# A change to a kernel

A Trainium2 kernel in Tile. Each change is traced through the code before it is run; then its result is given, and at the end why.

## The inputs

From the reference program:

~~~python
D_MODEL = 1024
BATCH = 1
SEQ = 512
DEPTH = 1
DEC_BATCH = 1
DEC_SEQ = 512
PAST_LEN = 128
A_HEADS = 8
A_HEAD_DIM = 64
A_WIDTH = A_HEADS * A_HEAD_DIM
DECAY_LORA = 64
ICLR_LORA = 64
GATE_LORA = 160
GN_EPS = 64e-5
B_HEADS = 8
Q_RANK = 256
KV_RANK = 128
QK_NOPE = 64
QK_ROPE = 32
V_DIM = 64
B_WIDTH = B_HEADS * V_DIM
ROPE_THETA = 10000.0
Q_BLOCK = 128
D_FF = ((8 * D_MODEL // 3 + 255) // 256) * 256
RMS_EPS = 1e-6
SHIFT_WIDTH = 3 * A_WIDTH + 2 * DECAY_LORA + 2 * ICLR_LORA + GATE_LORA
IN_SPLITS = (2 * D_MODEL, SHIFT_WIDTH, Q_RANK, KV_RANK, QK_ROPE)
N_IN = sum(IN_SPLITS)
A_SPLITS = (A_WIDTH, A_WIDTH, A_WIDTH, DECAY_LORA, DECAY_LORA, ICLR_LORA, ICLR_LORA, GATE_LORA)
kernel_name = "hybrid_rwkv7_mla_gated_encoder"
_drawn_inputs = setup_inputs
def setup_inputs(seed: int = 0) -> dict:
    key = jax.random.key(seed)
    ks = jax.random.split(key, 32)
    f32 = jnp.float32
    def nrm(k, shape, scale):
        return jax.random.normal(k, shape, f32) * scale
    return {
        "x_prompt": nrm(ks[0], (BATCH, SEQ, D_MODEL), 1.0),
        "x_sample": nrm(ks[1], (DEC_BATCH, DEC_SEQ, D_MODEL), 1.0),
        "norm_mix_g": 1.0 + nrm(ks[2], (DEPTH, D_MODEL), 0.02),
        "w_in": nrm(ks[3], (DEPTH, D_MODEL, N_IN), D_MODEL ** -0.5),
        "shift_mu": 0.3 + nrm(ks[4], (DEPTH, 2, SHIFT_WIDTH), 0.1),
        "decay_w2": nrm(ks[5], (DEPTH, 2, DECAY_LORA, A_WIDTH), 0.1 * DECAY_LORA ** -0.5),
        "decay_w0": nrm(ks[6], (DEPTH, 2, A_WIDTH), 1.0),
        "iclr_a2": nrm(ks[7], (DEPTH, 2, ICLR_LORA, A_WIDTH), 0.1 * ICLR_LORA ** -0.5),
        "iclr_a0": nrm(ks[8], (DEPTH, 2, A_WIDTH), 0.5),
        "gate_g2": nrm(ks[9], (DEPTH, GATE_LORA, A_WIDTH), GATE_LORA ** -0.5),
        "k_k": 0.85 + nrm(ks[10], (DEPTH, A_WIDTH), 0.05),
        "k_a": 1.0 + nrm(ks[11], (DEPTH, A_WIDTH), 0.05),
        "r_k": nrm(ks[12], (DEPTH, A_HEADS, A_HEAD_DIM), 0.1),
        "gn_g": 1.0 + nrm(ks[13], (DEPTH, A_WIDTH), 0.02),
        "gn_b": nrm(ks[14], (DEPTH, A_WIDTH), 0.02),
        "w_oa": nrm(ks[15], (DEPTH, A_WIDTH, D_MODEL), A_WIDTH ** -0.5),
        "q_norm_g": 1.0 + nrm(ks[16], (DEPTH, Q_RANK), 0.02),
        "w_uq": nrm(ks[17], (DEPTH, Q_RANK, B_HEADS * (QK_NOPE + QK_ROPE)), Q_RANK ** -0.5),
        "kv_norm_g": 1.0 + nrm(ks[18], (DEPTH, KV_RANK), 0.02),
        "w_ukv": nrm(ks[19], (DEPTH, KV_RANK, B_HEADS * (QK_NOPE + V_DIM)), KV_RANK ** -0.5),
        "w_ob": nrm(ks[20], (DEPTH, B_WIDTH, D_MODEL), B_WIDTH ** -0.5),
        "w_out": nrm(ks[21], (DEPTH, D_MODEL, D_MODEL), D_MODEL ** -0.5),
        "norm_ffn_g": 1.0 + nrm(ks[22], (DEPTH, D_MODEL), 0.02),
        "w_gu": nrm(ks[23], (DEPTH, D_MODEL, 2 * D_FF), D_MODEL ** -0.5),
        "w_down": nrm(ks[24], (DEPTH, D_FF, D_MODEL), D_FF ** -0.5),
        "final_norm_g": 1.0 + nrm(ks[25], (D_MODEL,), 0.02),
    }
def setup_inputs(seed=0):
    import zlib
    import numpy as np
    out = dict(_drawn_inputs(seed))
    spreads = {}
    factors = {'norm_mix_g': 4.338,
     'decay_w2': 8.0,
     'iclr_a2': 6.636,
     'k_k': 31.681,
     'gn_g': 119.031,
     'gn_b': 125.605,
     'q_norm_g': 8.0,
     'kv_norm_g': 8.0,
     'norm_ffn_g': 15.726,
     'final_norm_g': 22.095}
    for name, (base, spread) in spreads.items():
        noise = np.random.default_rng([zlib.crc32(name.encode()), seed]).standard_normal(out[name].shape)
        drawn = base * np.exp(spread * noise) if base else spread * noise
        out[name] = __import__('jax').numpy.asarray(drawn.astype(out[name].dtype))
    for name, factor in factors.items():
        out[name] = (out[name] * factor).astype(out[name].dtype)
    return out
~~~

## The kernel

This version passes the check below. Parts that the changes do not touch are left out, as marked.

~~~python
import math
from contextlib import ExitStack
import numpy as np
import concourse.bass as bass
import concourse.tile as tile
from concourse import mybir
from concourse._compat import with_exitstack
F32 = mybir.dt.float32
F32R = mybir.dt.float32r
AF = mybir.ActivationFunctionType
ALU = mybir.AluOpType
AX = mybir.AxisListType
PSUM = bass.MemoryType.PSUM
DRAM = bass.MemoryType.DRAM
P = 128
NB = 2
S = 512
D = 1024
KD = D // P
FF = 2816
NFF = FF // P
CH = 64
NCH = S // CH
NPAIR = 4
KAPPA = math.exp(-0.5)
RMS_EPS = 1e-6
GN_EPS = 64e-5
QSCALE = 96 ** -0.5
C_GMIX, C_GFFN, C_MU0, C_MU1, C_KK, C_KA, C_RK, C_GNG, C_GNB, C_W0, C_A0, C_QG, C_KVG = (
    0, 8, 16, 32, 48, 52, 56, 60, 64, 68, 76, 84, 86)
NCOL = 87
NF = 4
NST = 1
PSTAG = ("mg", 2)
ALAG = 2
NSTART = 27
L1, L2, L3 = 0.8, 0.7, 0.9
TL = 42
SLACK = 1.4
SLS = 1.4
PB = (4, 1)
PCE = lambda nc: nc.gpsimd
PRE = lambda nc: nc.vector
QLE = lambda nc: nc.vector
NT = 2
NBLK = 6
GD = 2
TCARGS = dict(schedule_with_timeline_sim=True)
LSPLIT = lambda nc: ((nc.gpsimd, 0, 16),)
T_W, T_A, T_G, T_X, T_R, T_K, T_V = 0, 1, 2, 3, 4, 8, 12
@with_exitstack
def trunk(ctx, tc, outs, x, w_in, w2, g2, w_uq, w_ukk, w_ukv, w_oab, w_out, w_gu, w_down,
# ... lines 53 to 55 left out
    def pool(stack, name, bufs=1, **kw):
        return stack.enter_context(tc.tile_pool(name=name, bufs=bufs, reuse_waits="tile", **kw))
    def ppool(stack, name, bufs=1):
        return stack.enter_context(tc.tile_pool(name=name, bufs=bufs, space=PSUM, reuse_waits="tile"))
    pe = {"cost": 0.0, "now": 0.0, "pin": False}
    def pin(ins, cost):
        if pe["pin"]:
            tc.keep_in_program_order(ins)
        pe["cost"] += cost
    def mm(out, lhsT, rhs, start=True, stop=True, **kw):
        n = math.prod(rhs.shape[1:]) * (1 if rhs.dtype == F32R else 4) / 2400
        pin(nc.tensor.matmul(out, lhsT, rhs, start=start, stop=stop, **kw), n if out.shape[0] > 64 else n / 2)
    def tr4(ps, src):
        for t in range(4):
            pin(nc.tensor.transpose(ps[:, t * P:(t + 1) * P], src(t), idn), P / 1200)
    def split(hi, lo, src, eng=None):
        nc.scalar.copy(hi, src)
        (eng or nc.vector).tensor_sub(lo, src, hi)
    def mm3(out, whi, wlo, xhi, xlo, start=True, stop=True, **kw):
        mm(out, whi, xhi, start=start, stop=False, **kw)
        yield 0
        mm(out, whi, xlo, start=False, stop=False, **kw)
        yield 0
        mm(out, wlo, xhi, start=False, stop=stop, **kw)
        yield 0
    const = pool(ctx, "const")
    dram = pool(ctx, "dram", space=DRAM)
    col = const.tile([P, NCOL], F32, name="col")
    nc.sync.dma_start(col, cols)
    idn = const.tile([P, P], F32, name="idn")
    nc.sync.dma_start(idn, ident)
    def cc(i, n=1, rows=slice(0, P)):
        return col[rows, i:i + n]
    c0 = const.tile([P, 16], F32, name="c0")
    half = const.tile([P, 16], F32, name="half")
    oka = const.tile([P, 4], F32, name="oka")
# ... lines 92 to 95 left out
    ones = const.tile([P, 1], F32, name="ones")
    nc.gpsimd.memset(ones, 1.0)
    mhalf = const.tile([P, 16], F32, name="mhalf")
    nc.gpsimd.memset(mhalf, -0.5)
    rwkv_in = [[dram.tile([P, 8, S], F32, name=f"rwkv_in{b}{p}") for p in range(NPAIR)] for b in range(NB)]
    gate_d = [[dram.tile([P, 2, S], F32, name=f"gate_d{b}{j}") for j in range(KD)] for b in range(NB)]
    o_d = [[dram.tile([P, S], F32, name=f"o_d{b}{p}") for p in range(NPAIR)] for b in range(NB)]
    y_d = [[dram.tile([P, S], F32, name=f"y_d{b}{p}") for p in range(NPAIR)] for b in range(NB)]
    def rstd_cols(dst, ss, n, scale, eps):
        nc.vector.tensor_scalar(dst, ss, scale, eps, op0=ALU.mult, op1=ALU.add)
        nc.gpsimd.tensor_tensor(dst, dst, mhalf[:, :n], op=ALU.pow)
    def row_stats(pp, sq, nh, name):
        ps = pp.tile([P, 512], F32, tag="mg", name=f"ss_{name}")
        sel = blk2sb if nh == 2 else ones
        for t in range(4):
            mm(ps[:, t * nh:(t + 1) * nh], sq[:, t * P:(t + 1) * P], sel)
        return ps[:, :4 * nh]
    def bcast_rows(sp, pp, rn, nh, name, rbtag):
        rb = sp.tile([P, S], F32, tag=rbtag[0], bufs=rbtag[1], name=f"rb_{name}")
        rb = rb.rearrange("p (t h c) -> p t h c", t=4, h=nh)
        nc.scalar.copy(rb, rn.rearrange("p (t h) -> p t h", t=4).unsqueeze(3).to_broadcast([P, 4, nh, P // nh]))
        ps = pp.tile([P, 512], F32, tag="mg", name=f"rbp_{name}")
        tr4(ps, lambda t: rb[:, t].rearrange("p h c -> p (h c)"))
        return ps
# ... lines 120 to 148 left out
    msk = cp.tile([P, P], F32, name="msk")
    nc.sync.dma_start(msk, mask2)
    rst = cp.tile([P, S], F32, name="rst")
    nc.sync.dma_start(rst, reset)
    b64 = cp.tile([P, P], F32, name="b64")
    nc.sync.dma_start(b64, blk64)
    blk2sb = cp.tile([P, 2], F32, name="blk2sb")
# ... lines 156 to 158 left out
    def pf(name):
        return psf.tile([P, S], F32, tag="f", bufs=NF, name=name)
    def mg(name):
        return psf.tile([P, S], F32, tag="mg", bufs=2, name=name)
    class _MG:
        def tile(self, shape, dt, tag=None, name=None):
            return mg(name)
    class _PS:
        def tile(self, shape, dt, tag=None, name=None):
            return psf.tile([P, S], F32, tag=PSTAG[0], bufs=PSTAG[1], name=name)
    class _PF:
        def tile(self, shape, dt, tag=None, name=None):
            return pf(name)
    e_d = [dram.tile([32, CH, CH], F32, name=f"e_d{i}") for i in range(2)]
    nt_d = [dram.tile([32, CH, CH], F32, name=f"nt_d{i}") for i in range(2)]
    bo_d = [[dram.tile([P, S], F32, name=f"bo_d{b}{p}") for p in range(NPAIR)] for b in range(NB)]
    mla_d = [dram.tile([P, 3, S], F32, name=f"mla_d{b}") for b in range(NB)]
    kr_d = [dram.tile([64, S], F32, name=f"kr_d{b}") for b in range(NB)]
# ... lines 177 to 180 left out
    h_hi = [hp.tile([P, KD, S], F32R, name=f"h_hi{b}") for b in range(NB)]
    h_lo = [hp.tile([P, KD, S], F32R, name=f"h_lo{b}") for b in range(NB)]
    wp = pool(hst, "w1", side="right")
    def norm_T(t, xt, sp, newps, gcol, hi, lo, name):
        ss = sp.tile([P, 1], F32, tag="nss", bufs=4, name=f"nss_{name}{t}")
        ht = sp.tile([P, D], F32, tag="nh", bufs=2, name=f"nh_{name}{t}")
# ... lines 187 to 189 left out
        ts = slice(t * P, (t + 1) * P)
        for g in range(2):
# ... lines 192 to 194 left out
            sc = sp.tile([P, 4, P], F32, tag="nsc", bufs=2, name=f"nsc_{name}{t}{g}")
# ... lines 196 to 199 left out
    def proj(ti, name):
        res = [pf(f"pj_{name}{b}") for b in range(NB)]
        wt = []
        for q in range(2):
            raw = wp.tile([P, 4 * P], F32, tag="wraw", bufs=2, name=f"wraw_{name}{q}")
            nc.sync.dma_start(raw, w_in[ti][:, q * 512:(q + 1) * 512])
            hi = wp.tile([P, 4 * P], F32R, tag="whi", bufs=2, name=f"whi_{name}{q}")
            lo = wp.tile([P, 4 * P], F32R, tag="wlo", bufs=2, name=f"wlo_{name}{q}")
# ... lines 208 to 216 left out
    def sh(name):
        return wp.tile([P, S], F32, tag="sh", bufs=2, name=name)
    def shifted(out, ps, ti, rows=slice(0, P)):
        nc.scalar.activation(out[rows], ps[rows], AF.Copy, scale=c0[rows, ti:ti + 1])
        nc.vector.scalar_tensor_tensor(out=out[rows, 1:S], in0=ps[rows, 0:S - 1], scalar=cc(C_MU0 + ti, 1, rows),
                                       in1=out[rows, 1:S], op0=ALU.mult, op1=ALU.add)
        nc.vector.scalar_tensor_tensor(out=out[rows, 0:S - 1], in0=ps[rows, 1:S], scalar=cc(C_MU1 + ti, 1, rows),
                                       in1=out[rows, 0:S - 1], op0=ALU.mult, op1=ALU.add)
    def rkv_tiles(p):
        for i, ti in enumerate((T_R, T_K, T_V)):
            for b, ps in enumerate((yield from proj(7 + 3 * p + i, f"rkv{p}{i}"))):
                t = sh(f"shr{p}{i}{b}")
                shifted(t, ps, ti + p)
                nc.sync.dma_start(rwkv_in[b][p][:, i], t)
    def gate_tile(j, e):
        for b, ps in enumerate((yield from proj(19 + 2 * j + e, f"gt{j}{e}"))):
            t = sh(f"gtt{j}{e}{b}")
            nc.scalar.activation(t, ps, AF.Tanh, scale=0.5)
            nc.sync.dma_start(gate_d[b][j][:, e], t)
    def mla_tiles():
        for i in range(3):
            for b, ps in enumerate((yield from proj(i, f"mla{i}"))):
                t = sh(f"mla{i}{b}")
                nc.scalar.copy(t, ps)
                nc.sync.dma_start(mla_d[b][:, i], t)
    with ExitStack() as s0:
        xp = pool(s0, "xp")
        xts = []
        for b in range(NB):
            xt = []
            for t in range(4):
                xtile = xp.tile([P, D], F32, tag="x", bufs=8, name=f"x{b}{t}")
# ... lines 249 to 254 left out
    def lora_phase():
        with ExitStack() as sl:
            lp = pool(sl, "lora")
            lw = [[lp.tile([P, S], F32R, name=f"lw{b}{i}") for i in range(2)] for b in range(NB)]
            la = [[lp.tile([P, S], F32R, name=f"la{b}{i}") for i in range(2)] for b in range(NB)]
            lg = [[lp.tile([P, S], F32R, name=f"lg{b}{i}") for i in range(2)] for b in range(NB)]
            lx = [[lp.tile([P, S], F32R, name=f"lx{b}{i}") for i in range(2)] for b in range(NB)]
            tosb = lp.tile([64, S], F32, name="tosb")
# ... lines 263 to 292 left out
            w2hi = lp.tile([P, 4, S], F32R, name="w2hi")
            w2lo = lp.tile([P, 4, S], F32R, name="w2lo")
            g2hi = lp.tile([P, 2, S], F32R, name="g2hi")
            g2lo = lp.tile([P, 2, S], F32R, name="g2lo")
            for i in range(4):
                t = lp.tile([P, S], F32, tag="raw", bufs=2, name=f"w2raw{i}")
                nc.sync.dma_start(t, w2[i])
                split(w2hi[:, i], w2lo[:, i], t)
            for i in range(2):
                t = lp.tile([P, S], F32, tag="raw", bufs=2, name=f"g2raw{i}")
                nc.sync.dma_start(t, g2[i])
                split(g2hi[:, i], g2lo[:, i], t)
            for p in range(NPAIR):
                for b in range(NB):
                    sl_p = slice(p * P, (p + 1) * P)
                    for i in range(4):
# ... lines 309 to 311 left out
                        t = lp.tile([P, S], F32, tag="lut", bufs=4, name=f"lut{b}{p}{i}")
# ... lines 313 to 321 left out
                    t = lp.tile([P, S], F32, tag="lut", bufs=4, name=f"lugt{b}{p}")
# ... lines 323 to 327 left out
    def attn_norms(ap, b):
        def nsq(nm):
            return ap.tile([P, S], F32, tag="nsq", bufs=1, name=nm)
        def normed(i0, n, gcol, dsts, nm):
            pq = ap.tile([P, n, S], F32, tag="pq", name=f"pq{nm}")
            nc.sync.dma_start(pq, mla_d[b][:, i0:i0 + n])
            rn = ap.tile([P, 8], F32, tag="rn", bufs=2, name=f"rn{nm}")
            for i in range(n):
                sq = nsq(f"sq{nm}{i}")
                nc.scalar.activation(sq, pq[:, i], AF.Square)
                yield 10 if i == 0 else 1.5
                ps = pf(f"ss_{nm}{i}")
                for t in range(4):
                    mm(ps[:, t:t + 1], sq[:, t * P:(t + 1) * P], ones)
                nc.scalar.copy(rn[:, i * 4:i * 4 + 4], ps[:, :4])
            if n == 2:
                nc.vector.tensor_add(rn[:, :4], rn[:, :4], rn[:, 4:])
            rstd_cols(rn[:, :4], rn[:, :4], 4, 1.0 / (n * P), RMS_EPS)
            yield 4
            rb = bcast_rows(ap, _PF(), rn[:, :4], 1, nm, ("qf", 1))
            for i in range(n):
                t = nsq(f"nf{nm}{i}")
                nc.vector.scalar_tensor_tensor(out=t, in0=pq[:, i], scalar=cc(gcol + i), in1=rb,
                                               op0=ALU.mult, op1=ALU.mult)
                split(*dsts[i], t)
            yield 1
        qn = [[ap.tile([P, S], F32R, tag=f"qn{i}{j}", name=f"qn{b}{i}{j}") for j in range(2)] for i in range(2)]
        yield from normed(0, 2, C_QG, qn, f"q{b}")
        kvn = [ap.tile([P, S], F32R, tag=f"kvn{j}", name=f"kvn{b}{j}") for j in range(2)]
        yield from normed(2, 1, C_KVG, [kvn], f"k{b}")
        return qn, kvn
    def attn_v(ap, b, kvn):
        wv = ap.tile([P, S], F32, tag="pr", bufs=ALAG + 1, name=f"wv{b}")
        nc.sync.dma_start(wv, w_ukv)
        wvh = ap.tile([P, S], F32R, tag="qh", bufs=2, name=f"wvh{b}")
        wvl = ap.tile([P, S], F32R, tag="ql", bufs=2, name=f"wvl{b}")
        split(wvh, wvl, wv)
        vt = ap.tile([P, 4, S], F32, tag="vt", name=f"vt{b}")
# ... lines 366 to 371 left out
        kr = ap.tile([64, S], F32, tag="pr", bufs=ALAG + 1, name=f"kr{b}")
        nc.sync.dma_start(kr, kr_d[b])
        kt = [[ap.tile([P, S], F32R, tag=f"kt{e}{j}", name=f"kt{b}{e}{j}") for j in range(2)] for e in range(2)]
# ... lines 375 to 379 left out
    def attn_k(ap, b, p, kvn):
        wk = ap.tile([P, P], F32, tag="wk", bufs=2, name=f"wk{b}{p}")
        nc.sync.dma_start(wk, w_ukk[p])
        wkh = ap.tile([P, P], F32R, tag="wkh", bufs=2, name=f"wkh{b}{p}")
        wkl = ap.tile([P, P], F32R, tag="wkl", bufs=2, name=f"wkl{b}{p}")
        split(wkh, wkl, wk)
        ps = pf(f"kps{b}{p}")
        yield from mm3(ps, wkh, wkl, kvn[0], kvn[1])
        return ps
    def attn_kt(kt, ps):
        for e in range(2):
            rows = slice(0, 64) if e == 0 else slice(64, 128)
            nc.scalar.copy(kt[e][0][rows], ps[rows])
            nc.vector.tensor_sub(kt[e][1][rows], ps[rows], kt[e][0][rows])
    def attn_q(ap, b, hd, qn, tab):
        wq = ap.tile([P, 2 * P], F32, tag="wq", bufs=2, name=f"wq{b}{hd}")
        nc.sync.dma_start(wq, w_uq[hd])
        wqh = ap.tile([P, 2 * P], F32R, tag="wqh", bufs=2, name=f"wqh{b}{hd}")
        wql = ap.tile([P, 2 * P], F32R, tag="wql", bufs=2, name=f"wql{b}{hd}")
        split(wqh, wql, wq, QLE(nc))
        ps = pf(f"qps{b}{hd}")
# ... lines 401 to 403 left out
        qf = ap.tile([P, S], F32, tag="qf", bufs=1, name=f"qf{b}{hd}")
        nc.vector.tensor_mul(qf, ps, tab[hd % 2])
        qh = ap.tile([P, S], F32R, tag="qh", bufs=2, name=f"qh{b}{hd}")
        ql = ap.tile([P, S], F32R, tag="ql", bufs=2, name=f"ql{b}{hd}")
        split(qh, ql, qf, QLE(nc))
        return qh, ql, pe["now"] + pe["cost"] + 2.6
    def attention(ap, tab):
        pending = []
        def finish():
# ... lines 413 to 428 left out
            ob = ap.tile([P, S], F32, tag="pr", bufs=ALAG + 1, name=f"ob{b}{p}")
# ... lines 430 to 432 left out
        for b in range(NB):
# ... lines 434 to 438 left out
            for hd in range(8):
                qh, ql, at = q
                e = hd % 2
                if e == 0:
                    pT = [ap.tile([P, 4, S], F32, tag="pT", bufs=2, name=f"pT{b}{hd + i}") for i in range(2)]
                for qb in range(4):
# ... lines 445 to 448 left out
                    mx = ap.tile([P, 4], F32, tag="mx", bufs=4, name=f"mx{b}{hd}{qb}")
                    nc.vector.reduce_max(mx[:, 0:1], sc, axis=AX.X)
                    nc.vector.tensor_scalar_mul(mx[:, 1:2], mx[:, 0:1], -QSCALE)
                    pr = ap.tile([P, S], F32, tag="pr", bufs=ALAG + 1, name=f"pr{b}{hd}{qb}")
# ... lines 453 to 477 left out
    zf = rp.tile([P, S], F32, tag="tmp", bufs=NT, name="zf")
    nc.gpsimd.memset(zf, 0.0)
    zr = rp.tile([P, P], mybir.dt.bfloat16, tag="zr", name="zr")
# ... lines 481 to 484 left out
    NI = 2
    HA, HB = slice(0, 64), slice(64, 128)
    Q = [slice(i * 32, i * 32 + 32) for i in range(4)]
    def tr_halves(name, src, dsts):
        ps = mg(name)
        tr4(ps, lambda t: src[:, t * P:(t + 1) * P])
        for dst, h in dsts:
            d2 = dst.rearrange("p (t o) k -> p o t k", o=2)
            for o in range(2):
                nc.scalar.copy(d2[:, o], ps[o * 64:(o + 1) * 64].rearrange("p (t c) -> p t c", t=4)[:, :, h * 64:(h + 1) * 64])
    class Unit:
        count = 0
        def __init__(self, b, p):
            self.b, self.p, self.nm = b, p, f"{b}{p}"
            self.par = Unit.count % 2
            Unit.count += 1
        def tmp(self, name):
            return rp.tile([P, S], F32, tag="tmp", bufs=NT, name=f"{name}{self.nm}")
        def prep(self, free):
            b, p, nm, tmp = self.b, self.p, self.nm, self.tmp
            kra, krb, arb, bka, bkb = [], [], [], [], []
            x3 = rp.tile([P, 3, S], F32, tag="rkv", bufs=1, name=f"rkv{nm}")
# ... lines 507 to 515 left out
            rn = rp.tile([P, 8], F32, tag="rn", bufs=2, name=f"rn{nm}")
# ... lines 517 to 520 left out
            nkk = rp.tile([P, S], F32, tag="nkk", bufs=1, name=f"nkk{nm}")
# ... lines 522 to 530 left out
            for d in range(NI):
                def rev(t):
                    return t[:, ::-1] if d else t
                c_ = tmp(f"c{d}")
                nc.sync.dma_start(c_, rwkv_in[b][p][:, 3 + d])
                a_ = rp.tile([P, S], F32, tag="a", bufs=1, name=f"a{nm}{d}")
                nc.sync.dma_start(a_, rwkv_in[b][p][:, 5 + d])
                nc.vector.tensor_tensor_scan(c_, rst, c_, 0.0, op0=ALU.mult, op1=ALU.add)
                pp_ = rp.tile([P, NCH, CH + 1], F32, tag="pp", bufs=2, name=f"pp{nm}{d}")
# ... lines 540 to 542 left out
                bt_ = rp.tile([P, S], F32, tag="bt", bufs=2, name=f"bt{nm}{d}")
                nc.vector.scalar_tensor_tensor(out=bt_, in0=rev(nkk), scalar=-1.0, in1=a_, op0=ALU.mult, op1=ALU.mult)
                nc.vector.tensor_mul(bt_, bt_, c_)
                kt_ = rp.tile([P, S], F32, tag="kt", bufs=2, name=f"kt{nm}{d}")
# ... lines 547 to 551 left out
            sva = rp.tile([P, NI, NCH, CH], F32, tag="sva", bufs=2, name=f"sva{nm}")
            svb = rp.tile([P, NI, NCH, CH], F32, tag="svb", bufs=2, name=f"svb{nm}")
            pc = rp.tile([P, NI, NCH], F32, tag="pc", bufs=2, name=f"pc{nm}")
# ... lines 555 to 557 left out
            for d, (rev, pp_, bt_, kt_) in enumerate(halves):
                ka_ = rp.tile([P, NCH, P], F32, tag="kra", bufs=4, name=f"kra{nm}{d}")
                kb_ = rp.tile([P, NCH, P], F32, tag="krb", bufs=4, name=f"krb{nm}{d}")
# ... lines 561 to 565 left out
                nt_ = rp.tile([P, NCH, CH], F32, tag="nt", bufs=1, name=f"nt{nm}{d}")
                rb_ = rp.tile([P, NCH, CH], F32, tag="arb", bufs=4, name=f"arb{nm}{d}")
# ... lines 568 to 584 left out
            for d, (rev, pp_, bt_, kt_) in enumerate(halves):
# ... lines 586 to 597 left out
                ba_ = rp.tile([P, NCH, CH], F32, tag="bka", bufs=4, name=f"bka{nm}{d}")
                bb_ = rp.tile([P, NCH, CH], F32, tag="bkb", bufs=4, name=f"bkb{nm}{d}")
# ... lines 600 to 616 left out
        def lanes(self):
            nm = self.nm
            nt, ed = nt_d[self.par], e_d[self.par]
            lane = rp.tile([P, 32, 32], F32, tag="lane", bufs=1, name=f"lane{nm}")
# ... lines 621 to 625 left out
            for eng, m0, m1 in LSPLIT(nc):
                el = rp.tile([P, m1 - m0, 32], F32, tag=f"el{m0}", bufs=1, name=f"el{nm}{m0}")
# ... lines 628 to 632 left out
            for s in range(31):
                n = 31 - s
                for eng, m0, m1, el in els:
# ... lines 636 to 638 left out
                    lt = rp.tile([P, 144], F32, tag=f"lt{m0}", bufs=1, name=f"lt{nm}{s}{m0}")
# ... lines 640 to 651 left out
        def merge(self):
# ... lines 653 to 655 left out
            for i in range(NI):
                e_ = rp.tile([P, NCH, CH], F32, tag="e", bufs=4, name=f"e{nm}{i}")
                def tmp3(name):
                    return rp.tile([P, NCH, 32], F32, tag=name, bufs=1, name=f"{name}{nm}{i}")
# ... lines 660 to 681 left out
        def state(self):
            nm, sva, svb, pc, ee = self.nm, self.sva, self.svb, self.pc, self.ee
            kra, krb, arb, bka, bkb = self.kra, self.krb, self.arb, self.bka, self.bkb
            op = psf.tile([P, S], F32, tag="o", bufs=1, name=f"o{nm}")
# ... lines 686 to 688 left out
            for c in range(NCH):
                s1 = psf.tile([P, NI, CH], F32, tag="st", bufs=NST, name=f"s1{nm}{c}")
# ... lines 691 to 693 left out
                rs_ = rp.tile([P, NI, CH], F32, tag="rs", bufs=3, name=f"rs{nm}{c}")
                nc.vector.tensor_copy(rs_, s1)
                def oslice(i):
                    cn = c if i == 0 else NCH - 1 - c
                    return slice(cn * CH, (cn + 1) * CH)
                def orev(i, t):
                    return t if i == 0 else t[:, ::-1]
# ... lines 701 to 707 left out
                if not last:
                    sp_ = rp.tile([P, NI, CH], F32, tag="rs", bufs=3, name=f"sp{nm}{c}")
# ... lines 710 to 712 left out
                s2 = psf.tile([P, NI, CH], F32, tag="st", bufs=NST, name=f"s2{nm}{c}")
# ... lines 714 to 719 left out
                if not last:
                    s3 = psf.tile([P, NI, CH], F32, tag="st", bufs=NST, name=f"s3{nm}{c}")
# ... lines 722 to 732 left out
        def post(self):
            b, p, nm = self.b, self.p, self.nm
            def tmp(name):
                return rp.tile([P, S], F32, tag="pt", bufs=1, name=f"{name}{nm}")
            os_ = rp.tile([P, S], F32, tag="os", bufs=1, name=f"os{nm}")
            nc.scalar.copy(os_, self.op)
            yield 1
            mp = psf.tile([P, S], F32, tag=PSTAG[0], bufs=PSTAG[1], name=f"mp{nm}")
# ... lines 741 to 747 left out
            rn = rp.tile([P, 8], F32, tag="rnp", bufs=2, name=f"gnr{nm}")
# ... lines 749 to 755 left out
    NU = len(units)
    def has(*k):
        return lambda: k in done
    def state_thread():
        for i in range(NU):
            yield has("merge", i)
            yield has("prep", i)
            yield 1
            yield from units[i].state()
            done.add(("state", i))
    def post_thread():
        for i in range(NU):
            yield has("state", i)
            yield from units[i].post()
            done.add(("post", i))
    def prep_thread():
        for i, (_, p) in enumerate(order):
            yield has("rkv", p)
            yield from units[i].prep(has("state", i - 2) if i > 1 else 0)
            done.add(("prep", i))
    def merge_thread():
        for i in range(NU):
            yield has("lanes", units[i].nm)
            yield "at", solved[units[i].nm]
            yield from units[i].merge()
            done.add(("merge", i))
    def fill_thread():
# ... lines 783 to 785 left out
        yield from mla_tiles()
        for j in range(KD):
            for e in range(2):
                yield from gate_tile(j, e)
        hst.close()
        with ExitStack() as sa:
            ap = pool(sa, "attn", side="right")
            tab = []
            for e, src in enumerate((te, to)):
                t = ap.tile([P, S], F32, name=f"tab{e}")
                nc.sync.dma_start(t, src)
                tab.append(t)
            yield from attention(ap, tab)
        mtiles(sw, 1, side="right")
        wop.append(pool(sw, "wo", side="right"))
        wq.append(wo_quarter(0, 0))
    def combine(b, cp_, newps, m):
        yo = [[cp_.tile([P, NPAIR, S], F32R, name=f"yo{b}{e}{j}") for j in range(2)] for e in range(2)]
        for e in (1, 0):
            for p in range(NPAIR):
                t = cp_.tile([P, S], F32, tag="ld", bufs=2, name=f"ld{b}{e}{p}")
                nc.sync.dma_start(t, (y_d, o_d)[e][b][p])
                if e == 0:
                    bg = cp_.tile([P, 2, S], F32, tag="g3", bufs=2, name=f"bg{b}{p}")
                    nc.sync.dma_start(bg[:, 0], bo_d[b][p])
                    nc.sync.dma_start(bg[:, 1], rwkv_in[b][p][:, 7])
                    nc.gpsimd.tensor_add(t, t, bg[:, 0])
                    nc.vector.tensor_mul(t, t, bg[:, 1])
                split(yo[e][0][:, p], yo[e][1][:, p], t)
        yield 8
        for j in range(KD):
            g_ = cp_.tile([P, 2, S], F32, tag="g3", bufs=2, name=f"g3{j}{b}")
            nc.sync.dma_start(g_, gate_d[b][j])
            for e in (1, 0):
                raw = cp_.tile([P, 4 * P], F32, tag="raw", bufs=2, name=f"wab{b}{j}{e}")
                nc.sync.dma_start(raw, w_oab[j][:, e * 512:(e + 1) * 512])
                wt = [cp_.tile([P, 4 * P], F32R, tag=f"w{i}", bufs=2, name=f"wab{b}{j}{e}{i}") for i in range(2)]
                split(*wt, raw)
                ps = newps(f"pab{j}{b}{e}")
                for k in range(NPAIR):
                    ws = slice(k * P, (k + 1) * P)
                    yield from mm3(ps, wt[0][:, ws], wt[1][:, ws], yo[e][0][:, k], yo[e][1][:, k],
                                   start=(k == 0), stop=(k == NPAIR - 1))
                nc.vector.scalar_tensor_tensor(out=g_[:, e], in0=g_[:, e], scalar=1.0, in1=ps,
                                               op0=ALU.add, op1=ALU.mult)
            nc.gpsimd.tensor_add(g_[:, 0], g_[:, 0], g_[:, 1])
            nc.scalar.activation(m[0][:, j], g_[:, 0], AF.Copy, scale=0.5)
            nc.vector.scalar_tensor_tensor(out=m[1][:, j], in0=g_[:, 0], scalar=0.5, in1=m[0][:, j],
                                           op0=ALU.mult, op1=ALU.subtract)
    p4 = ctx.enter_context(ExitStack())
    x2 = []
    mt = [None, None]
    m0st = ExitStack()
    def mtiles(st, b, **kw):
        mp_ = pool(st, f"m{b}", **kw)
        mt[b] = [mp_.tile([P, KD, S], F32R, name=f"m{b}{j}") for j in range(2)]
    sw = ExitStack()
    wop, wq = [], []
    def wo_quarter(b, q):
        hi = wop[0].tile([P, KD, 256], F32R, tag="woh", bufs=2, name=f"woh{b}{q}")
        lo = wop[0].tile([P, KD, 256], F32R, tag="wol", bufs=2, name=f"wol{b}{q}")
        for k2 in range(KD // 2):
            ks = slice(k2 * 2, k2 * 2 + 2)
            raw = wop[0].tile([P, 2, 256], F32, tag="raw", bufs=2, name=f"wor{b}{q}{k2}")
            nc.sync.dma_start(raw, w_out[ks, :, q * 256:(q + 1) * 256].rearrange("k p c -> p k c"))
            split(hi[:, ks], lo[:, ks], raw)
        return hi, lo
    def combine_thread():
        for i in range(NU):
            yield has("post", i)
        yield has("attn", 0)
        rst_.close()
        x2p = pool(p4, "x2p")
        x2.extend(x2p.tile([P, D], F32, name=f"x2_{t}") for t in range(8))
        for t in range(8):
            nc.sync.dma_start(x2[t], x[t // 4, (t % 4) * P:(t % 4 + 1) * P, :])
        mtiles(m0st, 0)
        with ExitStack() as s3:
            yield from combine(0, pool(s3, "c30"), mg, mt[0])
    done.add(("rkv", 0))
    drive([(200000, state_thread()), (150000, post_thread()), (120000, merge_thread()),
           (100000, prep_thread()), (0, fill_thread()), (0, combine_thread())])
    front.close()
    ps4 = ppool(p4, "ps4")
    BANKS = ("b0", "b1", "b2", "b3")
    rot = [0]
    def dn(name):
        rot[0] += 1
        return ps4.tile([P, 512], F32, tag=BANKS[rot[0] % 4], bufs=2, name=name)
    def run(gen):
        for _ in gen:
            pass
    def mm3x(*a, **kw):
        run(mm3(*a, **kw))
    def project(b, qs=range(4)):
        for q in qs:
            wh, wl = wq.pop() if wq else wo_quarter(b, q)
            for t in range(4):
                ts = slice(t * P, (t + 1) * P)
                ps = dn(f"pwo{b}{t}{q}")[:, 0:256]
                for k in range(KD):
                    mm3x(ps, mt[b][0][:, k, ts], mt[b][1][:, k, ts], wh[:, k], wl[:, k],
                         start=(k == 0), stop=(k == KD - 1))
                xv = x2[b * 4 + t][:, q * 256:(q + 1) * 256]
                nc.vector.tensor_add(xv, xv, ps)
    project(0)
    m0st.close()
    with ExitStack() as s3:
        run(combine(1, pool(s3, "c31", side="right"), dn, mt[1]))
        wq.append(wo_quarter(1, 0))
    KH = KD // 2
    def operand(pl, name):
        return [pl.tile([P, KH, S], F32R, name=f"{name}{i}") for i in range(2)]
    b1p = pool(p4, "b1p")
    B11, B21 = operand(b1p, "B11"), operand(b1p, "B21")
    fw = pool(p4, "fw")
    nst = ExitStack()
    np_ = pool(nst, "np4")
    def normed(b, t):
        xt, name = x2[b * 4 + t], f"{b}{t}"
        ss = np_.tile([P, 1], F32, tag="nss", bufs=4, name=f"nssf{name}")
        ht = np_.tile([P, D], F32, tag="nh", bufs=1, name=f"nhf{name}")
        nc.scalar.activation(ht, xt, AF.Square, accum_out=ss)
        rstd_cols(ss, ss, 1, 1.0 / D, RMS_EPS)
        nc.vector.tensor_scalar_mul(ht, xt, ss)
        res = []
        for g in range(2):
            ps = dn(f"nt_f{name}{g}")
            tr4(ps, lambda i: ht[:, (g * 4 + i) * P:(g * 4 + i + 1) * P])
            sc = np_.tile([P, KH, P], F32, tag="nsc", bufs=4, name=f"nscf{name}{g}")
            nc.vector.tensor_mul(sc, ps.rearrange("p (k t) -> p k t", k=KH),
                                 cc(C_GFFN + g * KH, KH).unsqueeze(2).to_broadcast([P, KH, P]))
            res.append(sc)
        return res
    def first_norm(t):
        ts = slice(t * P, (t + 1) * P)
        for dst, sc in zip((B11, B21), normed(0, t)):
            split(dst[0][:, :, ts], dst[1][:, :, ts], sc, nc.gpsimd)
    def second_norm(t):
        ts = slice(t * P, (t + 1) * P)
        b12, b22 = normed(1, t)
        b11h, b11l, b21h, b21l = (o[i][:, :, ts] for o in (B11, B21) for i in range(2))
        t_ = np_.tile([P, KH, P], F32, tag="nt", bufs=2, name=f"ntf{t}")
        def out(dst, src, eng):
            split(dst[0][:, :, ts], dst[1][:, :, ts], src, eng)
        out(B22, b22, nc.gpsimd)
        nc.vector.tensor_sub(t_, b12, b11h)
        nc.vector.tensor_sub(t_, t_, b11l)
        out(T1, t_, nc.gpsimd)
        nc.gpsimd.tensor_sub(b12, b22, b12)
        out(T3, b12, nc.vector)
        nc.vector.tensor_sub(t_, b22, t_)
        out(T2, t_, nc.vector)
        nc.gpsimd.tensor_sub(t_, b21h, t_)
        nc.gpsimd.tensor_add(t_, t_, b21l)
        out(T4, t_, nc.vector)
    def fw_raw(src, name):
        raw = fw.tile([P, D], F32, tag="raw", bufs=3, name=name)
        nc.sync.dma_start(raw, src)
        return raw
    def block(src, name):
        hi = fw.tile([P, 512], F32R, tag="bhi", bufs=NBLK, name=f"{name}h")
        lo = fw.tile([P, 512], F32R, tag="blo", bufs=NBLK, name=f"{name}l")
        split(hi, lo, src)
        return hi, lo
    def a_blocks(j):
        g, u = fw_raw(w_gu[j, 0], f"graw{j}"), fw_raw(w_gu[j, 1], f"uraw{j}")
        a11, a12, a21, a22 = g[:, :512], g[:, 512:], u[:, :512], u[:, 512:]
        def tmp(i):
            return fw.tile([P, 512], F32, tag="s", bufs=3, name=f"s{i}_{j}")
        yield block(a11, f"a11_{j}")
        s1, s2 = tmp(1), tmp(2)
        nc.gpsimd.tensor_add(s1, a21, a22)
        nc.gpsimd.tensor_sub(s2, s1, a11)
        yield block(s1, f"S1_{j}")
        yield block(s2, f"S2_{j}")
        yield block(a12, f"a12_{j}")
        s4 = tmp(4)
        nc.gpsimd.tensor_sub(s4, a12, s2)
        yield block(s4, f"S4_{j}")
        s3 = tmp(3)
        nc.gpsimd.tensor_sub(s3, a11, a21)
        yield block(s3, f"S3_{j}")
        yield block(a22, f"a22_{j}")
    a_d = [dram.tile([P, NB, S], F32, name=f"a_d{j}") for j in range(NFF)]
    def prod(ps, wt, op_, first):
        for k in range(KH):
            mm3x(ps, wt[0][:, k * P:(k + 1) * P], wt[1][:, k * P:(k + 1) * P], op_[0][:, k], op_[1][:, k],
                 start=(first and k == 0), stop=False, skip_group_check=True)
    ev = {}
    def bank(i, name):
        return ps4.tile([P, S], F32, tag=BANKS[i], bufs=2, name=name)
    def gate_up(j):
        blk = a_blocks(j)
        c11 = bank(0, f"pgA{j}")
        prod(c11, next(blk), B11, True)
        p1 = ev["p"].tile([P, S], F32, tag="p1", bufs=2, name=f"p1_{j}")
        nc.scalar.copy(p1, c11)
        yield
        y = bank(1, f"pgB{j}")
        prod(y, next(blk), T1, True)
        p5 = ev["p"].tile([P, S], F32, tag="p5", bufs=2, name=f"p5_{j}")
        nc.scalar.copy(p5, y)
        nc.gpsimd.tensor_add(p5, p5, p1)
        yield
        a = ev["p"].tile([P, NB, S], F32, tag="a", bufs=2, name=f"a{j}")
        x_ = bank(2, f"pgC{j}")
        prod(x_, next(blk), T2, True)
        nc.vector.tensor_add(a[:, 1], x_, p1)
        yield
        prod(c11, next(blk), B21, False)
        nc.scalar.activation(a[:, 0], c11, AF.Silu)
        yield
        prod(y, next(blk), B22, False)
        nc.vector.tensor_add(a[:, 1], a[:, 1], y)
        nc.scalar.activation(a[:, 1], a[:, 1], AF.Silu)
        yield
        prod(x_, next(blk), T3, False)
        nc.vector.tensor_add(p5, p5, x_)
        nc.vector.tensor_mul(a[:, 1], a[:, 1], p5)
        wt = next(blk)
        yield
        prod(x_, wt, T4, False)
        nc.vector.tensor_add(p1, p1, x_)
        nc.vector.tensor_mul(a[:, 0], a[:, 0], p1)
        nc.sync.dma_start(a_d[j], a)
    project(1, range(2))
    for t in range(4):
        first_norm(t)
    project(1, range(2, 4))
    sw.close()
    tp_ = ctx.enter_context(ExitStack())
    tpp = pool(tp_, "tpp", side="right")
    B22, T1, T2, T3, T4 = (operand(tpp, n) for n in ("B22", "T1", "T2", "T3", "T4"))
    for t in range(4):
        second_norm(t)
    nst.close()
    evst = ExitStack()
    ev["p"] = pool(evst, "evp")
    st = [gate_up(j) for j in range(NFF)]
    for j in range(NFF):
        for i in range(7):
            next(st[j], None)
            if j and i == 1:
                next(st[j - 1], None)
    next(st[-1], None)
    tp_.close()
    fp = pool(p4, "fp", side="right")
    groups = [[0]] + [list(range(g, min(g + GD, NFF))) for g in range(1, NFF, GD)]
    fg = fin = None
    for gi, grp in enumerate(groups):
        acts, wds = [], []
        for j in grp:
            pieces = []
            for nm, src in (("a", a_d[j].rearrange("p b s -> p (b s)")), ("d", w_down[j])):
                if gi == 0:
                    raw = fw_raw(src, f"{nm}raw{j}")
                    pieces.append([block(raw[:, i * 512:(i + 1) * 512], f"{nm}{j}{i}") for i in range(2)])
                else:
                    raw = fp.tile([P, D], F32, tag="raw", bufs=3, name=f"{nm}raw{j}")
                    nc.sync.dma_start(raw, src)
                    hi = fp.tile([P, 2, 512], F32R, tag=f"{nm}hi", bufs=4, name=f"{nm}hi{j}")
                    lo = fp.tile([P, 2, 512], F32R, tag=f"{nm}lo", bufs=4, name=f"{nm}lo{j}")
                    r2 = raw.rearrange("p (i c) -> p i c", i=2)
                    split(hi, lo, r2)
                    pieces.append([(hi[:, i], lo[:, i]) for i in range(2)])
            acts.append(pieces[0]), wds.append(pieces[1])
        if gi == 1:
            evst.close()
            fin = pool(p4, "fin")
            fg = fin.tile([P, D], F32, name="fg")
            nc.sync.dma_start(fg, fng)
        lastg = gi == len(groups) - 1
        for tt in range(8):
            b, t = tt // 4, tt % 4
            ts = slice(t * P, (t + 1) * P)
            for hf in range(2):
                ps = dn(f"pdn{gi}{tt}{hf}")
                for n in range(len(grp)):
                    mm3x(ps, acts[n][b][0][:, ts], acts[n][b][1][:, ts], *wds[n][hf],
                         start=(n == 0), stop=(n == len(grp) - 1))
                xv = x2[tt][:, hf * 512:(hf + 1) * 512]
                nc.vector.tensor_add(xv, xv, ps)
            if lastg:
                ss = fin.tile([P, 1], F32, tag="fss", bufs=2, name=f"fss{tt}")
                junk = fin.tile([P, D], F32, tag="fj", bufs=1, name=f"fj{tt}")
                nc.scalar.activation(junk, x2[tt], AF.Square, accum_out=ss)
                rstd_cols(ss, ss, 1, 1.0 / D, RMS_EPS)
                nc.vector.scalar_tensor_tensor(out=x2[tt], in0=x2[tt], scalar=ss, in1=fg, op0=ALU.mult, op1=ALU.mult)
                nc.sync.dma_start((out_p, out_s)[b][t * P:(t + 1) * P, :], x2[tt])
def layout(i):
    f = np.float32
# ... lines 1078 to 1081 left out
    A = 2048
    kr = 4384 + np.arange(32)
    rot = np.concatenate([kr[16:], kr[:16]])
    cols = [4000 + np.arange(128), 4128 + np.arange(128), 4256 + np.arange(128), None,
            3584 + np.arange(128), 3712 + np.arange(128), 3840 + np.arange(128)]
    for p in range(4):
        for o in (0, 512, 1024):
            cols.append(A + o + p * 128 + np.arange(128))
    for j in range(8):
        cols.append(j * 128 + np.arange(128))
        cols.append(1024 + j * 128 + np.arange(128))
    wt = np.zeros((len(cols), P, KD, P), f)
    for t, c in enumerate(cols):
        if c is None:
            c = np.concatenate([kr, rot, 3968 + np.arange(32)])
        wt[t, :, :, :len(c)] = w[:, c].reshape(KD, P, len(c)).transpose(1, 0, 2)
# ... lines 1098 to 1122 left out
    def put(c, v):
        v = v.reshape(-1, P).T
        cl[:, c:c + v.shape[1]] = v
# ... lines 1126 to 1169 left out
def kernel(**inputs):
# ... lines 1171 to 1174 left out
    for k, v in layout(inputs).items():
        arrays[f"in_{k}"] = v
        args[k] = nc.dram_tensor(f"in_{k}", v.shape, mybir.dt.from_np(v.dtype), kind="ExternalInput").ap()
    outs = [nc.dram_tensor(f"out_{i}", (S, D), F32, kind="ExternalOutput").ap() for i in range(NB)]
# ... lines 1179 to 1183 left out
~~~

## The check

Each version is built for the chip and then run in the instruction-level simulator with its race detector on. The run must end, and the outputs must be finite and agree with the reference within bounds. A version can fail by a data race, a semaphore race, a deadlock, NaN or inf, wrong values, a read of memory that it has not written, or a refusal by the build. The simulator fills memory that was never written with NaN and refuses most reads of bytes that still belong to an earlier tile. Tile gives a tile its slot at its first write; tiles of one tag take their slots in the order in which the code first writes them, while other ready work may be reordered; a deadlock over slots is found when the kernel is built. The race detector takes semaphore waits and drains, with what follows from them, as order. Queue order serves between TensorE's matmuls and transposes, except in the row-tile case below; on another engine it does not order a compute instruction's write after an earlier compute instruction's read, whatever the distance. It also counts as data races, when nothing orders them, two engines on one PSUM bank and 32-partition quadrant, reads included; two matmuls from different row tiles of one tiling mode into one bank and quadrant; and two Pool instructions in which different Q7 cores both read or both write the same 16 partitions, the cores being counted from each operand's start partition. A wait on an engine's compute instruction covers its earlier compute instructions. Most reads of SBUF or PSUM bytes last written under another tensor's name are refused, padding included.

## Change 1, to the kernel above

~~~diff
--- before.py
+++ after.py
@@ -43,8 +43,7 @@
 PRE = lambda nc: nc.vector
 QLE = lambda nc: nc.vector
 NT = 2
-NBLK = 6
-GD = 2
+NBLK = 5
 TCARGS = dict(schedule_with_timeline_sim=True)
 LSPLIT = lambda nc: ((nc.gpsimd, 0, 16),)
 T_W, T_A, T_G, T_X, T_R, T_K, T_V = 0, 1, 2, 3, 4, 8, 12
@@ -796,6 +795,7 @@
                 nc.sync.dma_start(t, src)
                 tab.append(t)
             yield from attention(ap, tab)
+        fwr.append(pool(ctx, "fwr", side="right"))
         mtiles(sw, 1, side="right")
         wop.append(pool(sw, "wo", side="right"))
         wq.append(wo_quarter(0, 0))
@@ -840,7 +840,7 @@
         mp_ = pool(st, f"m{b}", **kw)
         mt[b] = [mp_.tile([P, KD, S], F32R, name=f"m{b}{j}") for j in range(2)]
     sw = ExitStack()
-    wop, wq = [], []
+    wop, wq, fwr = [], [], []
     def wo_quarter(b, q):
         hi = wop[0].tile([P, KD, 256], F32R, tag="woh", bufs=2, name=f"woh{b}{q}")
         lo = wop[0].tile([P, KD, 256], F32R, tag="wol", bufs=2, name=f"wol{b}{q}")
@@ -877,18 +877,17 @@
             pass
     def mm3x(*a, **kw):
         run(mm3(*a, **kw))
-    def project(b, qs=range(4)):
-        for q in qs:
-            wh, wl = wq.pop() if wq else wo_quarter(b, q)
-            for t in range(4):
-                ts = slice(t * P, (t + 1) * P)
-                ps = dn(f"pwo{b}{t}{q}")[:, 0:256]
-                for k in range(KD):
-                    mm3x(ps, mt[b][0][:, k, ts], mt[b][1][:, k, ts], wh[:, k], wl[:, k],
-                         start=(k == 0), stop=(k == KD - 1))
-                xv = x2[b * 4 + t][:, q * 256:(q + 1) * 256]
-                nc.vector.tensor_add(xv, xv, ps)
-    project(0)
+    def project(b, q, ws, ts_=range(4)):
+        for t in ts_:
+            ts = slice(t * P, (t + 1) * P)
+            ps = dn(f"pwo{b}{t}{q}")[:, 0:256]
+            for k in range(KD):
+                mm3x(ps, mt[b][0][:, k, ts], mt[b][1][:, k, ts], ws[0][:, k], ws[1][:, k],
+                     start=(k == 0), stop=(k == KD - 1))
+            xv = x2[b * 4 + t][:, q * 256:(q + 1) * 256]
+            nc.vector.tensor_add(xv, xv, ps)
+    for q in range(4):
+        project(0, q, wq.pop() if wq else wo_quarter(0, q))
     m0st.close()
     with ExitStack() as s3:
         run(combine(1, pool(s3, "c31", side="right"), dn, mt[1]))
@@ -896,9 +895,9 @@
     KH = KD // 2
     def operand(pl, name):
         return [pl.tile([P, KH, S], F32R, name=f"{name}{i}") for i in range(2)]
-    b1p = pool(p4, "b1p")
-    B11, B21 = operand(b1p, "B11"), operand(b1p, "B21")
-    fw = pool(p4, "fw")
+    bst = ExitStack()
+    bp_ = pool(bst, "bp")
+    B11, B21, B22, T1 = (operand(bp_, n) for n in ("B11", "B21", "B22", "T1"))
     nst = ExitStack()
     np_ = pool(nst, "np4")
     def normed(b, t):
@@ -912,7 +911,7 @@
         for g in range(2):
             ps = dn(f"nt_f{name}{g}")
             tr4(ps, lambda i: ht[:, (g * 4 + i) * P:(g * 4 + i + 1) * P])
-            sc = np_.tile([P, KH, P], F32, tag="nsc", bufs=4, name=f"nscf{name}{g}")
+            sc = np_.tile([P, KH, P], F32, tag=f"nsc{g}", bufs=(4, 2)[g], name=f"nscf{name}{g}")
             nc.vector.tensor_mul(sc, ps.rearrange("p (k t) -> p k t", k=KH),
                                  cc(C_GFFN + g * KH, KH).unsqueeze(2).to_broadcast([P, KH, P]))
             res.append(sc)
@@ -921,26 +920,30 @@
         ts = slice(t * P, (t + 1) * P)
         for dst, sc in zip((B11, B21), normed(0, t)):
             split(dst[0][:, :, ts], dst[1][:, :, ts], sc, nc.gpsimd)
+    def combo(dst, t, src, eng):
+        ts = slice(t * P, (t + 1) * P)
+        split(dst[0][:, :, ts], dst[1][:, :, ts], src, eng)
     def second_norm(t):
         ts = slice(t * P, (t + 1) * P)
         b12, b22 = normed(1, t)
-        b11h, b11l, b21h, b21l = (o[i][:, :, ts] for o in (B11, B21) for i in range(2))
-        t_ = np_.tile([P, KH, P], F32, tag="nt", bufs=2, name=f"ntf{t}")
-        def out(dst, src, eng):
-            split(dst[0][:, :, ts], dst[1][:, :, ts], src, eng)
-        out(B22, b22, nc.gpsimd)
-        nc.vector.tensor_sub(t_, b12, b11h)
-        nc.vector.tensor_sub(t_, t_, b11l)
-        out(T1, t_, nc.gpsimd)
+        combo(B22, t, b22, nc.gpsimd)
+        t1 = np_.tile([P, KH, P], F32, tag="nt", bufs=2, name=f"ntf{t}")
+        nc.vector.tensor_sub(t1, b12, B11[0][:, :, ts])
+        nc.vector.tensor_sub(t1, t1, B11[1][:, :, ts])
+        combo(T1, t, t1, nc.gpsimd)
         nc.gpsimd.tensor_sub(b12, b22, b12)
-        out(T3, b12, nc.vector)
-        nc.vector.tensor_sub(t_, b22, t_)
-        out(T2, t_, nc.vector)
-        nc.gpsimd.tensor_sub(t_, b21h, t_)
-        nc.gpsimd.tensor_add(t_, t_, b21l)
-        out(T4, t_, nc.vector)
+        return b12
+    def other_combos(t, t3):
+        ts = slice(t * P, (t + 1) * P)
+        combo(T3, t, t3, nc.vector)
+        nc.vector.tensor_add(t3, t3, B11[0][:, :, ts])
+        nc.vector.tensor_add(t3, t3, B11[1][:, :, ts])
+        combo(T2, t, t3, nc.vector)
+        nc.gpsimd.tensor_sub(t3, B21[0][:, :, ts], t3)
+        nc.gpsimd.tensor_add(t3, t3, B21[1][:, :, ts])
+        combo(T4, t, t3, nc.gpsimd)
     def fw_raw(src, name):
-        raw = fw.tile([P, D], F32, tag="raw", bufs=3, name=name)
+        raw = fwr[0].tile([P, D], F32, tag="raw", bufs=3, name=name)
         nc.sync.dma_start(raw, src)
         return raw
     def block(src, name):
@@ -957,9 +960,12 @@
         s1, s2 = tmp(1), tmp(2)
         nc.gpsimd.tensor_add(s1, a21, a22)
         nc.gpsimd.tensor_sub(s2, s1, a11)
+        if j < 2:
+            yield block(a12, f"a12_{j}")
         yield block(s1, f"S1_{j}")
         yield block(s2, f"S2_{j}")
-        yield block(a12, f"a12_{j}")
+        if j > 1:
+            yield block(a12, f"a12_{j}")
         s4 = tmp(4)
         nc.gpsimd.tensor_sub(s4, a12, s2)
         yield block(s4, f"S4_{j}")
@@ -982,23 +988,31 @@
         p1 = ev["p"].tile([P, S], F32, tag="p1", bufs=2, name=f"p1_{j}")
         nc.scalar.copy(p1, c11)
         yield
+        def left():
+            prod(c11, next(blk), B21, False)
+            a = ev["p"].tile([P, NB, S], F32, tag="a", bufs=2, name=f"a{j}")
+            nc.scalar.activation(a[:, 0], c11, AF.Silu)
+            return a
+        if j < 2:
+            a = left()
+            yield
         y = bank(1, f"pgB{j}")
         prod(y, next(blk), T1, True)
         p5 = ev["p"].tile([P, S], F32, tag="p5", bufs=2, name=f"p5_{j}")
         nc.scalar.copy(p5, y)
+        yield
+        x_ = bank(2, f"pgC{j}")
+        prod(x_, next(blk), T2, True)
+        e1 = ev["p"].tile([P, S], F32, tag="e1", bufs=1, name=f"e1_{j}")
+        nc.vector.tensor_add(e1, x_, p1)
         nc.gpsimd.tensor_add(p5, p5, p1)
         yield
-        a = ev["p"].tile([P, NB, S], F32, tag="a", bufs=2, name=f"a{j}")
-        x_ = bank(2, f"pgC{j}")
-        prod(x_, next(blk), T2, True)
-        nc.vector.tensor_add(a[:, 1], x_, p1)
-        yield
-        prod(c11, next(blk), B21, False)
-        nc.scalar.activation(a[:, 0], c11, AF.Silu)
-        yield
+        if j > 1:
+            a = left()
+            yield
         prod(y, next(blk), B22, False)
-        nc.vector.tensor_add(a[:, 1], a[:, 1], y)
-        nc.scalar.activation(a[:, 1], a[:, 1], AF.Silu)
+        nc.vector.tensor_add(e1, e1, y)
+        nc.scalar.activation(a[:, 1], e1, AF.Silu)
         yield
         prod(x_, next(blk), T3, False)
         nc.vector.tensor_add(p5, p5, x_)
@@ -1009,30 +1023,52 @@
         nc.vector.tensor_add(p1, p1, x_)
         nc.vector.tensor_mul(a[:, 0], a[:, 0], p1)
         nc.sync.dma_start(a_d[j], a)
-    project(1, range(2))
+    wo1 = [wq.pop() if wq else wo_quarter(1, 0), wo_quarter(1, 1)]
+    for q in range(2):
+        for t in range(4):
+            project(1, q, wo1[q], [t])
+            if t % 2:
+                first_norm(q * 2 + t // 2)
+    wo1 = [wo_quarter(1, q) for q in (2, 3)]
+    t3 = []
     for t in range(4):
-        first_norm(t)
-    project(1, range(2, 4))
+        for q in (2, 3):
+            project(1, q, wo1[q - 2], [t])
+        if t:
+            t3.append(second_norm(t - 1))
     sw.close()
+    fw = pool(ctx, "fw", side="right")
     tp_ = ctx.enter_context(ExitStack())
     tpp = pool(tp_, "tpp", side="right")
-    B22, T1, T2, T3, T4 = (operand(tpp, n) for n in ("B22", "T1", "T2", "T3", "T4"))
-    for t in range(4):
-        second_norm(t)
-    nst.close()
+    T2, T3, T4 = (operand(tpp, n) for n in ("T2", "T3", "T4"))
+    for t in range(3):
+        other_combos(t, t3[t])
+    st = [gate_up(j) for j in range(NFF)]
     evst = ExitStack()
-    ev["p"] = pool(evst, "evp")
-    st = [gate_up(j) for j in range(NFF)]
+    class _EV:
+        def tile(self, *a, **kw):
+            if "q" not in ev:
+                nst.close()
+                ev["q"] = pool(evst, "evp")
+            return ev["q"].tile(*a, **kw)
+    ev["p"] = _EV()
+    t3.append(second_norm(3))
+    other_combos(3, t3[3])
+    for i in range(2):
+        for j in range(2):
+            next(st[j])
     for j in range(NFF):
-        for i in range(7):
+        for i in range(2 if j < 2 else 0, 7):
             next(st[j], None)
-            if j and i == 1:
+            if j and i == 2:
                 next(st[j - 1], None)
     next(st[-1], None)
     tp_.close()
-    fp = pool(p4, "fp", side="right")
-    groups = [[0]] + [list(range(g, min(g + GD, NFF))) for g in range(1, NFF, GD)]
-    fg = fin = None
+    evst.close()
+    bst.close()
+    fp = pool(p4, "fp")
+    groups = [[0]] + [[g, g + 1] for g in range(1, NFF - 3, 2)] + [[NFF - 3, NFF - 2, NFF - 1]]
+    fg = None
     for gi, grp in enumerate(groups):
         acts, wds = [], []
         for j in grp:
@@ -1051,9 +1087,7 @@
                     pieces.append([(hi[:, i], lo[:, i]) for i in range(2)])
             acts.append(pieces[0]), wds.append(pieces[1])
         if gi == 1:
-            evst.close()
-            fin = pool(p4, "fin")
-            fg = fin.tile([P, D], F32, name="fg")
+            fg = fp.tile([P, D], F32, name="fg")
             nc.sync.dma_start(fg, fng)
         lastg = gi == len(groups) - 1
         for tt in range(8):
@@ -1067,8 +1101,8 @@
                 xv = x2[tt][:, hf * 512:(hf + 1) * 512]
                 nc.vector.tensor_add(xv, xv, ps)
             if lastg:
-                ss = fin.tile([P, 1], F32, tag="fss", bufs=2, name=f"fss{tt}")
-                junk = fin.tile([P, D], F32, tag="fj", bufs=1, name=f"fj{tt}")
+                ss = fp.tile([P, 1], F32, tag="fss", bufs=2, name=f"fss{tt}")
+                junk = fp.tile([P, D], F32, tag="fj", bufs=1, name=f"fj{tt}")
                 nc.scalar.activation(junk, x2[tt], AF.Square, accum_out=ss)
                 rstd_cols(ss, ss, 1, 1.0 / D, RMS_EPS)
                 nc.vector.scalar_tensor_tensor(out=x2[tt], in0=x2[tt], scalar=ss, in1=fg, op0=ALU.mult, op1=ALU.mult)
~~~

### Trace

1. The hunks in order.
 - `NBLK` goes 6 to 5 (tags `bhi`, `blo`); `GD` is removed.
 - Pool `fwr` opens on the right, before `m1` and `wo`.
 - `wop, wq, fwr` are lists.
 - `project` now takes one quarter, its weights and a token list.
 - `bp` holds B11, B21, B22, T1 on the left.
 - `nsc` becomes `nsc0` (4) and `nsc1` (2).
 - `second_norm` is split into itself and `other_combos`.
 - `fw_raw` uses `fwr[0]`, tag `raw`, still `bufs=3`.
 - `a_blocks` yields a12 early for j<2.
 - `gate_up` gains `left()` and an `e1` tile.
 - The driver runs two steps of `st[0]` and `st[1]` alternately; `evp` opens lazily.
 - The down projection has new groups and takes `fg`, `fss`, `fj` from `fp`.

2. Space at the fullest late point, after `tpp` opens. Left: x2 32768, `bp` 65536, `np4` = 128 + 4096 + 8192 + 4096 + 4096 = 20608. Right: `fwr` 12288, `fw` = 10240 + 10240 + 6144 = 26624, `tpp` 49152. The sum is 206976, plus the constants. The earlier version at the same point: 32768 + 32768 + 43008 + 16512 + 81920 = 206976, the same number. The printed constants, about 4.1 KiB, bring it to roughly 211200 against about 212,800, so it fits. `evp` is 4 + 4 + 2 + 8 = 18 KiB and replaces the 20608 bytes of `np4`.
   During the front phase the right side holds 12 + 32 + 36 = 80 KiB where attention stood; the attention pool's printed tags already reach about 79 KiB, and its hidden lines prevent an exact total.

3. Stack order of the pools. Right: `fwr`, `m1`, `wo`, `c31`; `c31` closes, `sw.close()` removes `wo` and `m1`, then `fw` and `tpp` open over `fwr`. Left: `x2p`, `bp`, `np4`; the first `_EV.tile` closes `nst` and opens `evp` in its place. Later `tp_`, `evst` and `bst` close from the top. By the first `_EV.tile` call, `second_norm(3)` and `other_combos(3, t3[3])` have been emitted, so no later code uses `np_`.

4. Is the arithmetic kept? `b12` becomes t3 = b22 - b12. T2 was b22 - (b12 - b11), that is t3 + b11, which the two `tensor_add` lines form from B11's hi and lo parts. T4 = b21 - T2 follows. For j<2 the blocks come as a11, a12, S1, S2, S4, S3, a22 and meet B11, B21, T1, T2, B22, T3, T4. The pairs match the old ones. The left half is c11 with `start` only on its first matmul, unchanged.

5. Slots of `nsc0`. t3[0], t3[1], t3[2] hold three of four while norms for t = 0..2 are made; `other_combos` for these three comes before `second_norm(3)`. Four suffice. `nsc1` is released by the `combo(B22, ...)` and the subtraction within one call.

6. Weights for the two output quarters: `wo1` holds two `woh` and two `wol` tiles, equal to `bufs=2`; quarters 2 and 3 follow the last use of quarters 0 and 1. No cycle arises there.

7. The alternating start of `gate_up`. First trip, i=0, j=0: `blk = a_blocks(0)` and its first `next` run `g, u = fw_raw(...), fw_raw(...)`. So g0 and u0 take raw slots 0 and 1; a11_0 is made from g0. Then j=1: g1 takes raw slot 2, and u1 is the fourth tile of a tag with `bufs=3`. Which tile can u1 replace?
   - g0 is still to be read by `block(a12, ...)`, by `tensor_sub(s2, s1, a11)`, by `tensor_sub(s4, a12, s2)` and by `tensor_sub(s3, a11, a21)`.
   - u0 is still to be read by s1, by s3 and by `block(a22, ...)`.
   - g1 is read by its own later blocks.
   A release depends on every accessor of the tile, so u1's DMA needs at least s4_0 and s3_0 to have run.

8. Second trip, i=1. j=0: `left()` calls `next(blk)`, which resumes after a11, takes `s1, s2 = tmp(1), tmp(2)`, writes s1_0 and s2_0, then yields a12_0. j=1 does likewise: `nc.gpsimd.tensor_add(s1, a21, a22)` writes s1_1 from u1, and `tensor_sub(s2, s1, a11)` writes s2_1. The early yield of a12 for j<2 postpones only the blocks S1 and S2; the two GpSimd lines stand above the `if j < 2`. So s1_1 needs u1 already here.

9. Order of tag `s` (three slots), as the code writes it: s1_0, s2_0, s1_1, s2_1, and only then s4_0 and s3_0, which the main loop reaches with `i in range(2, 7)` for j=0. Tiles of one tag are first written in that order. So s4_0 comes after s1_1 and s2_1.

10. Can the scheduler escape by running `st[0]` ahead? Its S1_0 and S2_0 blocks and matmuls may run early, since they add no `s` tile. But s4_0 cannot be first written before s1_1. The cycle is: u1's load waits for the release of g0 (or u0, or g1); g0's release waits for s4_0 and s3_0; s4_0's first write waits for s1_1's first write; s1_1 reads u1.
   The other candidates: u0's release needs s3_0, which is behind s4_0; g1's needs s2_1, which needs s1_1. Every route returns to u1.

11. Did the old order have this? There `st[0]` went through all seven steps before `st[1]` began, and `wt = next(blk)` takes a22 in the sixth step. All readers of g0 and u0 were therefore written before g1 and u1, and the tag order of `s` was s1_0, s2_0, s4_0, s3_0, s1_1. Nothing waited for a later tile. The cycle is new with the driver loop `for i in range(2): for j in range(2): next(st[j])`.

12. Remaining places. Block slots: at the alternating point a11_0, a11_1, a12_0, a12_1 use four of five and their matmuls free them. PSUM: banks `b0` have two slots, c11 of j=0 and of j=1; the next c11 follows j=0's last use. `e1` with one slot is written and read inside one j before the next. Groups: [0], [1,2] to [17,18], [19,20,21] cover all 22; three tiles of `ahi` against four slots only wait for the preceding group's matmuls. `fp` with `fg` and `fj` is about 84 KiB, beside 32 + 38 KiB.

13. Weighing: values, space and pool order hold on the printed lines. The slot cycle through `raw` and `s` does not depend on timing, and the build meets it before any simulation. The forecast is a deadlock over slots, found at build.

Verdict before the run: it deadlocks (chance of passing: 6 in 100).

### Result

The version deadlocked.

~~~text
DeadlockException: Deadlock detected!
Tile uraw1_12949 (needed by I-12950, InstDMACopy from kernel.py::947) is waiting for a slot of tag 'raw' of pool 'fwr' (bufs=3); all of that tag's slots are held by graw0_12920, graw1_12947, uraw0_12922.
If the tiles on a line above must be live at the same time, raise bufs= for their tag or give some of them another tag.
  line 1213, in kernel: with tile.TileContext(nc, **TCARGS) as tc:
~~~

## Trying a fix

Steps 7 to 10 of the trace found this fault. The message's `uraw1` is step 7's fourth `raw` tile; `graw0`, `uraw0` and `graw1` hold all three slots of `fwr`. A repair must keep `u1` unwritten until `s4_0` and `s3_0` exist, and both early blocks need only the g tiles.

~~~diff
--- before.py
+++ after.py
@@ -953,14 +953,16 @@
         return hi, lo
     def a_blocks(j):
-        g, u = fw_raw(w_gu[j, 0], f"graw{j}"), fw_raw(w_gu[j, 1], f"uraw{j}")
-        a11, a12, a21, a22 = g[:, :512], g[:, 512:], u[:, :512], u[:, 512:]
+        g = fw_raw(w_gu[j, 0], f"graw{j}")
+        a11, a12 = g[:, :512], g[:, 512:]
         def tmp(i):
             return fw.tile([P, 512], F32, tag="s", bufs=3, name=f"s{i}_{j}")
         yield block(a11, f"a11_{j}")
+        if j < 2:
+            yield block(a12, f"a12_{j}")
+        u = fw_raw(w_gu[j, 1], f"uraw{j}")
+        a21, a22 = u[:, :512], u[:, 512:]
         s1, s2 = tmp(1), tmp(2)
         nc.gpsimd.tensor_add(s1, a21, a22)
         nc.gpsimd.tensor_sub(s2, s1, a11)
-        if j < 2:
-            yield block(a12, f"a12_{j}")
         yield block(s1, f"S1_{j}")
         yield block(s2, f"S2_{j}")
~~~

The tag `raw` now begins g0, g1, u0, u1, and `s` begins s1_0, s2_0, s4_0, s3_0, s1_1. When u1 is written, every reader of g0 and u0 stands earlier, so three slots suffice. No pool grows; a fourth `raw` slot would add 4096 bytes where space is tight. The block, PSUM and `evp` slots follow program order. What remains is a fault hidden behind the deadlock, such as one at the lazily opened `evp`; none is visible, so passing is likely. Chance of passing: 86 in 100.

The patched version passed the check.

The run confirms that the slot deadlock is gone and that no other fault shows in the check; the patched version was not run on a chip. The patch cures the fault for the check and keeps the alternating start. It gives up requesting each u tile together with its g tile, for every `j` and not just the first two. The try's "must" is too strong as a rule for the code order of `u1`: leaving both loads in place and moving only the `s1` and `s2` lines below the early yield would also put `s4_0` and `s3_0` before `s1_1` in tag `s`, which opens the cycle; that variant was not run. The printed code shows no second place to mend.

## Why change 1 failed

Two rules decide it: by the stated check, tiles of one tag are first written in code order; and Tile frees a slot only after all accessors of its tile. Before the change, each `gate_up` ran to its end before the next one loaded anything, so the readers of one block's g and u tiles always preceded the next block's loads.

On a chip. The build stops while the instructions are being ordered, so no program exists and nothing reaches a chip.

The trace in hindsight. Steps 7 to 10 decided it, and they hold, as does step 11 on the old order. The recounted space agrees: `bp` 65536, `np4` 20608, `fw` 26624, sum 206976 before constants. A fourth `raw` slot alone would not have helped: `s4_0` would wait for a slot behind `s1_1`, whose block follows S4_0's in tag `bhi`. A fourth slot in `raw` and in `s` adds 6144 bytes, 213120 before constants against about 212,800. The front-phase space rested on left-out attention lines; the patched version leaves all pools as they were and passes, which settles that doubt for the check.

To carry over. When generators that were run one after another are interleaved, count the tiles of each tag held at the interleaving point against `bufs`, and follow whether every holder has an accessor that waits, by its data or by the write order of a tag, for the waiting load.
